# A change to a kernel

A Trainium2 kernel in raw Bass. Each change is traced through the code before it is run; then its result is given, and at the end why.

## The inputs

From the reference program:

~~~python
D_MODEL = 2048
BATCH = 1
SEQ = 256
DEPTH = 1
N_MIXERS = 2
EPS = 1e-6
ML_HEADS = 8
ML_DQK = 128
ML_DV = 256
ML_CHUNK = 64
GATE_CAP = 15.0
SW_HEADS = 32
SW_KV_HEADS = 4
SW_HEAD_DIM = 64
SW_WINDOW = 128
SW_BLOCK = 128
D_FF = 5632
CONV_WIDTH = 3
kernel_name = "hybrid_mlstm_swa_convffn_adaln"
_drawn_inputs = setup_inputs
def setup_inputs(seed: int = 0) -> dict:
    key = jax.random.key(seed)
    ks = jax.random.split(key, 24)
    D, F = D_MODEL, D_FF
    H = ML_HEADS
    ml_in = 2 * H * ML_DQK + 2 * H * ML_DV + 2 * H
    sw_in = (SW_HEADS + 2 * SW_KV_HEADS) * SW_HEAD_DIM
    def nrm(k, shape, scale):
        return jax.random.normal(k, shape, jnp.float32) * scale
    f_bias = jnp.linspace(3.0, 6.0, H, dtype=jnp.float32)
    gate_bias = jnp.concatenate([nrm(ks[4], (H,), 0.1), f_bias + nrm(ks[5], (H,), 0.1)])
    return {
        "x": nrm(ks[0], (BATCH, SEQ, D), 1.0),
        "c": nrm(ks[1], (BATCH, D), 1.0),
        "l0_w_mod": nrm(ks[2], (D, 6 * D), 0.5 * D ** -0.5),
        "l0_b_mod": nrm(ks[3], (6 * D,), 0.01),
        "l0_w_in": nrm(ks[6], (D, ml_in), D ** -0.5),
        "l0_gate_bias": gate_bias,
        "l0_h_norm": 1.0 + nrm(ks[7], (H * ML_DV,), 0.02),
        "l0_w_out": nrm(ks[8], (H * ML_DV, D), (H * ML_DV) ** -0.5),
        "l0_w_up": nrm(ks[9], (D, 2 * F), D ** -0.5),
        "l0_conv_w": nrm(ks[10], (CONV_WIDTH, 2 * F), CONV_WIDTH ** -0.5),
        "l0_conv_b": nrm(ks[11], (2 * F,), 0.01),
        "l0_w_down": nrm(ks[12], (F, D), F ** -0.5),
        "l1_w_mod": nrm(ks[13], (D, 6 * D), 0.5 * D ** -0.5),
        "l1_b_mod": nrm(ks[14], (6 * D,), 0.01),
        "l1_w_qkv": nrm(ks[15], (D, sw_in), D ** -0.5),
        "l1_q_norm": 1.0 + nrm(ks[16], (SW_HEAD_DIM,), 0.02),
        "l1_k_norm": 1.0 + nrm(ks[17], (SW_HEAD_DIM,), 0.02),
        "l1_sinks": nrm(ks[18], (SW_HEADS,), 1.0),
        "l1_w_out": nrm(ks[19], (SW_HEADS * SW_HEAD_DIM, D), (SW_HEADS * SW_HEAD_DIM) ** -0.5),
        "l1_w_up": nrm(ks[20], (D, 2 * F), D ** -0.5),
        "l1_conv_w": nrm(ks[21], (CONV_WIDTH, 2 * F), CONV_WIDTH ** -0.5),
        "l1_conv_b": nrm(ks[22], (2 * F,), 0.01),
        "l1_w_down": nrm(ks[23], (F, D), F ** -0.5),
    }
def setup_inputs(seed=0):
    import zlib
    import numpy as np
    out = dict(_drawn_inputs(seed))
    spreads = {}
    factors = {'l0_b_mod': 4.938, 'l0_h_norm': 78.974, 'l0_conv_b': 87.613}
    for name, (base, spread) in spreads.items():
        noise = np.random.default_rng([zlib.crc32(name.encode()), seed]).standard_normal(out[name].shape)
        drawn = base * np.exp(spread * noise) if base else spread * noise
        out[name] = __import__('jax').numpy.asarray(drawn.astype(out[name].dtype))
    for name, factor in factors.items():
        out[name] = (out[name] * factor).astype(out[name].dtype)
    return out
~~~

## The kernel

This version passes the check below. Parts that the changes do not touch are left out, as marked.

~~~python
import concourse.bass as bass
from concourse import mybir
from contextlib import ExitStack
def hybrid_mlstm_convffn_adaln_kernel(nc, x_d, c_d, w_mod, b_mod, w_in, gate_bias, h_norm, w_out,
                                      w_up, conv_w, conv_b, w_down, out_d):
    f32 = mybir.dt.float32
    f32r = mybir.dt.float32r
    ALU = mybir.AluOpType
    ACT = mybir.ActivationFunctionType
    ds = bass.ds
    P = 128
    SEQ, D = x_d.shape[1], x_d.shape[2]
    TB = SEQ // P
    KT = D // P
    H = gate_bias.shape[0] // 2
    DV = h_norm.shape[0] // H
    DK = (w_in.shape[1] - 2 * H * DV - 2 * H) // (2 * H)
    F = w_down.shape[0]
    FT = F // P
    COL_K, COL_V, COL_O, COL_G = H * DK, 2 * H * DK, 2 * H * DK + H * DV, 2 * H * DK + 2 * H * DV
    EPS, GATE_CAP = 1e-6, 15.0
    QUARTER = 512
# ... lines 23 to 26 left out
    U_V, U_HEAD, U_OUT = 0, 16, 48
# ... lines 28 to 43 left out
    Y_OUT, Y_DOWN = 0, [4, 8, 12]
    C_SH1, C_SC1, C_G1, C_SH2, C_SC2, C_G2 = (D * n for n in range(6))
    MOD_ORDER = [C_SC1, C_SH1, C_G1, C_SC2, C_SH2, C_G2]
    with ExitStack() as ctx:
        def sem(name):
            return ctx.enter_context(nc.semaphore(name))
        KB = 1024
        BASE = (nc.sbuf_base + 63) // 64 * 64
        def place(name, shape, offset, dt=f32):
            return nc.alloc_sbuf_tensor_at(name, shape, dt, offset=BASE + offset)
# ... lines 54 to 60 left out
        hm_hi = place("hm_hi", [P, KT, SEQ], 120 * KB, f32r)
        hm_lo = place("hm_lo", [P, KT, SEQ], 136 * KB, f32r)
        v = place("v", [P, TB, H * DV], 152 * KB)
        o_hi = place("o_hi", [P, KT * SEQ], 168 * KB, f32r)
        o_lo = place("o_lo", [P, KT * SEQ], 184 * KB, f32r)
        tail = 200 * KB
        xn = place("xn", [P, TB, D], 168 * KB)
        xnT = place("xnT", [P, KT, SEQ], 184 * KB)
        act_hi = place("act_hi", [P, 16 * SEQ], 152 * KB, f32r)
        act_lo = place("act_lo", [P, 16 * SEQ], 168 * KB, f32r)
# ... lines 71 to 97 stand in the diff
        ident = place("ident", [P, P], tail)
        ones = place("ones", [P, P], tail + 512)
        mask = place("mask", [P, SEQ], tail + KB)
        o_sig = place("o_sig", [P, 2 * SEQ], tail + 2 * KB)
        y_tmp = place("y_tmp", [P, TB, QUARTER], tail + 2 * KB)
        cT = place("cT", [P, KT], tail + 6144)
        hnT = place("hnT", [P, KT], tail + 6208)
        cvT = place("cvT", [P, 4 * 2 * FT], tail + 6272)
        scale_p = place("scale_p", [P, KT], tail + 7680)
        shift_p = place("shift_p", [P, KT], tail + 7744)
        a_em = place("a_em", [P, 4, H], tail + 7808)
# ... lines 109 to 114 stand in the diff
        sp_began, pool_began = sem("sp_began"), sem("pool_began")
        x_in = [sem(f"x_in{t}") for t in range(TB)]
        wg_in = sem("wg_in")
# ... lines 118 to 124 left out
        mod_done = sem("mod_done")
# ... lines 126 to 132 left out
        sc_made = sem("sc_made")
        sq_made = sem("sq_made")
        ms_made = sem("ms_made")
        rstd_made = sem("rstd_made")
# ... lines 137 to 146 stand in the diff
                                                    sem("nm_made"), sem("em_made"))
        aem_ready, aem_made = sem("aem_ready"), sem("aem_made")
        g_summed, g_bc_made = sem("g_summed"), sem("g_bc_made")
        a_free = sem("a_free")
# ... lines 151 to 153 left out
        exp_made, probs_made, pv_done = sem("exp_made"), sem("probs_made"), sem("pv_done")
        den_step, rden_made = sem("den_step"), sem("rden_made")
        h_ss_made, h_ms_made, h_rstd_made = sem("h_ss_made"), sem("h_ms_made"), sem("h_rstd_made")
        h_made, hT_ready, sig_made = sem("h_made"), sem("hT_ready"), sem("sig_made")
        gated_made, o_hi_made, o_made = sem("gated_made"), sem("o_hi_made"), sem("o_made")
        y_scaled = sem("y_scaled")
        x_added = sem("x_added")
# ... lines 161 to 173 left out
        def _(sp):
            def load(use, src, shape_k, plus=0):
                sp.wait_ge(raw_done, plus * 2 + 2 * use + 2)
                sp.sem_inc(sp_began, 1)
                dst = raw[:, use % 4, :].rearrange("p (k n) -> p k n", k=shape_k)
# ... lines 179 to 277 left out
        def _(pool):
# ... lines 279 to 287 left out
            nc.gpsimd.memset(ident[:], 0.0).then_inc(pool_step, 1)
# ... lines 289 to 298 left out
            def clear_acc(n):
                pool.wait_ge(colsum_done, n - 1)
                nc.gpsimd.memset(acc[:, n % 2, :], 0.0).then_inc(acc_cleared, 1)
                pool.wait_ge(acc_cleared, n + 1)
                col = MOD_ORDER[n]
# ... lines 304 to 329 stand in the diff
                         .then_inc(sig_made, 1)
                pool.wait_ge(h_ss_made, 2 * h + 2)
                pool.sem_inc(pool_began, 1)
                nc.gpsimd.tensor_scalar(h_ms, h_ss, 1.0 / DV, EPS, ALU.mult, ALU.add)\
                         .then_inc(h_ms_made, 1)
                pool.wait_ge(h_ms_made, h + 1)
                nc.gpsimd.tensor_tensor(h_rstd, h_ms, minus_half, ALU.pow)\
                         .then_inc(h_rstd_made, 1)
                pool.wait_ge(o_hi_made, h + 1)
# ... lines 339 to 348 stand in the diff
                    part = x[:, t, ds((yq % 4 + i) * QUARTER, QUARTER)]
                    nc.gpsimd.tensor_tensor(part, part, y_tmp[:, t, :], ALU.add).then_inc(x_added, 1)
            with pool.Fori(0, 4) as i:
                add_y(Y_OUT, i)
            rstd_of_x(1)
            clear_acc(5)
            for n, tiles in enumerate(CHUNKS):
                with pool.Fori(0, tiles // 2) as i:
                    for k in range(2):
                        pair = PAIR0[n] + k
                        unit = A_UP[n] + 2 * k + 1
                        part = ds((2 * i + k) * SEQ, SEQ)
                        pool.wait_ge(silu_made, 2 * i + pair + 1)
                        pool.wait_ge(a_free, 4 + 4 * i + unit + 1)
                        nc.gpsimd.tensor_tensor(act_full[:, k, :], conv_gate[:, k, :],
                                                conv_val[:, k, :], ALU.mult).then_inc(prod_made, 1)
# ... lines 365 to 372 left out
        def _(act):
            def split_hi(v, plus=0):
                if v >= 2 * N_UNITS:
                    return
                if v % 2 == 0:
                    act.wait_ge(raw_in[v // 2 % 4], 16 * (MODS_ALONE // 4 + v // 8 + 1) + 2 * plus)
                nc.scalar.activation(w_hi[:, v % 4, :],
                                     raw[:, v // 2 % 4, (v % 2) * HALF:(v % 2 + 1) * HALF],
                                     ACT.Copy).then_inc(w_hi_made, 1)
            def first_half(u, plus=0):
                act.wait_ge(half_done, 2 * u + 1 + plus)
                split_hi(2 * u + 4, plus)
            def second_half(u, plus=0):
                act.wait_ge(half_done, 2 * u + 2 + plus)
            def sums_of_squares():
                for t in range(TB):
                    nc.scalar.activation(xn[:, t, :], x[:, t, :], ACT.Square,
                                         accum_out=ss[:, t:t + 1]).then_inc(sq_made, 1)
            def normalise(n):
                act.wait_ge(rstd_made, n + 1)
                for t in range(TB):
                    nc.scalar.activation(xn[:, t, :], x[:, t, :], ACT.Copy,
                                         scale=rstd[:, t:t + 1]).then_inc(xn_made, 1)
            def copy_xT(n):
                for g in range(KT // 2):
                    act.wait_ge(xT_ready, n * KT // 2 + g + 1)
                    nc.scalar.activation(xnT[:, 2 * g:2 * g + 2, :].rearrange("p k t -> p (k t)"),
                                         ps[:, 4 + g % 4, :], ACT.Copy).then_inc(xT_copied, 1)
            def modulate_hi(n, first, last):
                for k in range(first, last):
                    nc.scalar.activation(hm_hi[:, k, :], xnT[:, k, :], ACT.Identity,
                                         bias=shift_p[:, k:k + 1], scale=scale_p[:, k:k + 1])\
                             .then_inc(hm_hi_made, 1)
# ... lines 406 to 426 left out
            def scale_shift(n, bank, out, plus_one):
                act.wait_ge(colsum_done, n + 1)
                if plus_one:
                    nc.scalar.activation(out[:], ps[:, bank, 0:KT], ACT.Copy, bias=1.0)\
                             .then_inc(sc_made, 1)
                else:
                    nc.scalar.activation(out[:], ps[:, bank, 0:KT], ACT.Copy).then_inc(sc_made, 1)
            scale_shift(0, 0, scale_p, True)
            scale_shift(1, 1, shift_p, False)
            act.wait_ge(sc_made, 2)
# ... lines 437 to 439 left out
            with act.Fori(0, 2) as i:
                for r in range(8):
                    first_half(U_V + r, 16 * i)
                    second_half(U_V + r, 16 * i)
                    if r % 4 == 3:
                        for t in range(TB):
                            nc.scalar.activation(v[:, t, ds((2 * i + r // 4) * QUARTER, QUARTER)],
                                                 ps[:, 2 * (r // 4) + t, :], ACT.Copy)\
# ... lines 448 to 455 stand in the diff
                    nc.scalar.activation(g_bc[:, b * QUARTER:(b + 1) * QUARTER], ps[:, 4 + b, :],
                                         ACT.Copy).then_inc(a_free, 1)
            copy_g_bc(0)
            first_half(U_HEAD)
# ... lines 460 to 476 stand in the diff
            split_hi(2 * U_HEAD + 7)
            act.wait_ge(nm_made, 1)
            nc.scalar.activation(em_row[:], neg_m[:], ACT.Exp).then_inc(em_made, 1)
# ... lines 480 to 488 stand in the diff
                second_half(u, plus)
                act.wait_ge(gated_made, 2 * h + 2)
                nc.scalar.activation(o_sig[:, 0:SEQ], ps[:, 6, 0:SEQ], ACT.Tanh, scale=0.5)\
                         .then_inc(a_free, 1)
                split_hi(2 * u + 5, plus)
                act.wait_ge(gaps_made, 2 * h + 2)
                nc.scalar.activation(weights[:], weights[:], ACT.Exp, scale=-1.0).then_inc(exp_made, 1)
                first_half(u + 1, plus)
                second_half(u + 1, plus)
                nc.scalar.activation(o_sig[:, SEQ:2 * SEQ], ps[:, 7, 0:SEQ], ACT.Tanh, scale=0.5)\
                         .then_inc(a_free, 1)
                split_hi(2 * u + 7, plus)
# ... lines 501 to 507 stand in the diff
                    first_half(u + 2, plus)
                    second_half(u + 2, plus)
# ... lines 510 to 519 stand in the diff
            nc.scalar.preload_act_table_set("exp_and_others")
# ... lines 521 to 540 stand in the diff
                        u, pair = U_UP[n] + r, PAIR0[n] + r // 2
                        a = A_UP[n] + r
                        dst = (conv_val if r % 2 else conv_gate)[:, r // 2, :]
                        col = 2 * i + (FT if r % 2 else 0) + pair
                        first_half(u, 8 * i)
                        if r % 2:
                            act.wait_ge(a_free, 4 * i + 4 + a)
# ... lines 548 to 551 left out
                        nc.scalar.activation(dst, ps[:, 4 + r, 0:SEQ], ACT.Identity,
                                             bias=cvT[:, ds(col + 3 * 2 * FT, 1)],
                                             scale=cvT[:, ds(col + 2 * 2 * FT, 1)])\
# ... lines 555 to 571 left out
        def _(dve):
            def split_lo(v, plus=0):
                if v >= 2 * N_UNITS:
                    return
                dve.wait_ge(w_hi_made, v + 1 + plus)
                nc.vector.tensor_tensor(w_lo[:, v % 4, :],
                                        raw[:, v // 2 % 4, (v % 2) * HALF:(v % 2 + 1) * HALF],
                                        w_hi[:, v % 4, :].bitcast(f32), ALU.subtract)\
                         .then_inc(raw_done, 1)
            def add_mod(m, tile, plus=0):
                chunk, k = m // KT, m - MODS_ALONE
                dve.wait_ge(acc_ready[chunk % 2], 16 * (chunk // 2))
                dve.wait_ge(mod_in[m % 2], 16 * (k // 2 + 1) + 8 * plus)
                dve.wait_ge(mod_done, k + 2 + plus)
                part = acc[:, chunk % 2, :]
                nc.vector.scalar_tensor_tensor(out=part, in0=mod_raw[:, m % 2, :],
                                               scalar=cT[:, ds(tile, 1)], in1=part,
                                               op0=ALU.mult, op1=ALU.add).then_inc(mod_done, 1)
# ... lines 590 to 613 left out
            nc.vector.tensor_scalar(gate_b15, gate_b, 1.0 / GATE_CAP, None, ALU.mult)\
                     .then_inc(gb_scaled, 1)
            dve.wait_ge(sc_made, 2)
            for g in range(4):
                modulate_lo(0, 4 * g, 4 * g + 4)
                split_lo(g)
            with dve.Fori(0, 2) as i:
                for r in range(8):
# ... lines 622 to 629 stand in the diff
                     .then_inc(b_made, 1)
            dve.wait_ge(b_made, 1)
            nc.vector.scalar_tensor_tensor(out=a_row[:], in0=th_i[:], scalar=GATE_CAP, in1=neg_b[:],
                                           op0=ALU.mult, op1=ALU.add).then_inc(a_made, 1)
            dve.wait_ge(a_made, 1)
            nc.vector.tensor_tensor_scan(m_row[:], a_row[:], a_row[:], 0.0, ALU.max, ALU.max)\
# ... lines 636 to 644 stand in the diff
                else:
                    u, m, plus, mplus = U_HEAD + 2, 3 * KT, 8 * h, 2 * h
                dve.wait_ge(scores_made, h + 1)
                nc.vector.tensor_scalar(m_sel[:], m_row[:], ident[0:H, ds(h, 1)], None, ALU.mult)\
                         .then_inc(m_sel_made, 1)
                split_lo(2 * u + 4, plus)
# ... lines 651 to 653 left out
                nc.vector.scalar_tensor_tensor(out=weights[:, 0:SEQ], in0=ps[:, 0, 0:SEQ],
                                               scalar=a_em[:, 0, ds(h, 1)], in1=mask[:, 0:SEQ],
                                               op0=ALU.subtract, op1=ALU.max).then_inc(gaps_made, 1)
                nc.vector.scalar_tensor_tensor(out=weights[:, SEQ:SEQ + P], in0=ps[:, 0, P:SEQ],
                                               scalar=a_em[:, 1, ds(h, 1)], in1=mask[:, 0:P],
                                               op0=ALU.subtract, op1=ALU.max).then_inc(gaps_made, 1)
                dve.wait_ge(exp_made, h + 1)
                dve.wait_ge(pv_done, h + 1)
                nc.vector.scalar_tensor_tensor(out=probs[:], in0=ps[:, 1, 0:SEQ + P],
                                               scalar=float(DK) ** -0.5, in1=weights[:],
                                               op0=ALU.mult, op1=ALU.mult).then_inc(probs_made, 1)
                split_lo(2 * u + 6, plus)
                split_lo(2 * u + 7, plus)
                dve.wait_ge(pv_done, h + 2)
                den = ps[:, 2:4, DV]
                nc.vector.tensor_scalar(neg_den, den, -1.0, None, ALU.mult).then_inc(den_step, 1)
# ... lines 670 to 672 left out
                nc.vector.tensor_tensor(den_max, den_abs,
                                        a_em[:, 2:4, ds(h, 1)].rearrange("p a o -> p (a o)"),
                                        ALU.max).then_inc(den_step, 1)
                dve.wait_ge(den_step, 3 * h + 3)
                nc.vector.reciprocal(rden, den_max).then_inc(rden_made, 1)
                if not last:
# ... lines 679 to 685 stand in the diff
                    split_lo(2 * u + 9, plus)
# ... lines 687 to 721 stand in the diff
                with dve.Fori(0, tiles // 2) as i:
                    for r in range(4):
# ... lines 724 to 748 left out
                gates = 4 + A_G2 + 4
# ... lines 750 to 764 left out
        def _(pe):
            mm = nc.tensor.matmul
            def a_unit(u, a, plus=0, aplus=0, need=None):
                pe.wait_ge(a_free, a + 1 + aplus)
                out = ps[:, 4 + a % 4, 0:SEQ]
                for half in range(2):
# ... lines 771 to 774 left out
                    for j in range(KT // 2):
# ... lines 776 to 780 left out
                        last = mm(out, lo, hm_hi[:, k, :], start=False, stop=(k == KT - 1))
                    last.then_inc(half_done, 1)
            def b_unit(u, banks, group, groups, act_hi3, act_lo3, plus=0):
                for half in range(2):
                    v = 2 * u + half
                    pe.wait_ge(raw_done, RAW0 + v + 1 + plus)
                    for j in range(2):
                        k = 4 * group + 2 * half + j
                        first, final = k == 0, k == 4 * groups - 1
                        hi = w_hi[:, v % 4, j * QUARTER:(j + 1) * QUARTER]
                        lo = w_lo[:, v % 4, j * QUARTER:(j + 1) * QUARTER]
                        for t in range(TB):
                            out = ps[:, banks + t, :]
                            s_hi = act_hi3[:, k, t * P:(t + 1) * P]
                            s_lo = act_lo3[:, k, t * P:(t + 1) * P]
                            mm(out, s_hi, hi, start=first, stop=False)
                            mm(out, s_hi, lo, start=False, stop=False)
                            last = mm(out, s_lo, hi, start=False, stop=final)
                    last.then_inc(half_done, 1)
            def column_sums(n, bank):
                for k in range(KT):
                    last = mm(ps[:, bank, k:k + 1], acc[:, n % 2, k * P:(k + 1) * P], ones[:, 0:1],
                              start=True, stop=True)
                last.then_inc(colsum_done, 1)
            def gate_rows(n, g):
                for b in range(4):
                    last = mm(ps[:, 4 + b, :], ones[:], acc[:, n % 2, b * QUARTER:(b + 1) * QUARTER],
                              start=True, stop=True)
                    last.then_inc(g_summed, 1)
# ... lines 810 to 819 stand in the diff
                            last = nc.tensor.transpose(
                                ps[:, 4 + g % 4, j * SEQ + t * P:j * SEQ + (t + 1) * P],
                                xn[:, t, k * P:(k + 1) * P], ident[:])
                    last.then_inc(xT_ready, 1)
            pe.wait_ge(consts_made, 4)
            pe.wait_ge(silu_c, 1)
            nc.tensor.transpose(ps[:, 0, 0:KT], c_rows[:], ident[0:KT, 0:KT]).then_inc(params_T, 1)
            pe.wait_ge(hn_in, 16)
            nc.tensor.transpose(ps[:, 1, 0:KT], hn_rows[:], ident[0:KT, 0:KT]).then_inc(params_T, 1)
            pe.wait_ge(cv_in, 32)
            for j in range(4):
                last = nc.tensor.transpose(ps[:, 2, j * 2 * FT:(j + 1) * 2 * FT], cv_rows[:, j, :],
                                           ident[0:2 * FT, 0:2 * FT])
            last.then_inc(params_T, 1)
# ... lines 834 to 839 left out
            pe.wait_ge(sc_made, 2)
            pe.wait_ge(params_made, 3)
            with pe.Fori(0, 2) as i:
                for r in range(8):
                    if r % 4 == 0:
# ... lines 845 to 871 stand in the diff
                for t in range(TB):
                    c0 = (2 * j + t) * H
                    last = mm(ps[:, 0, c0:c0 + H], row[:, t * P:(t + 1) * P], ident[0:H, 0:H],
# ... lines 875 to 880 stand in the diff
                else:
                    u, a, plus, aplus = U_HEAD + 2, A_HEAD + 2, 8 * h, 4 * h
                a_unit(u, a, plus, aplus)
                pe.wait_ge(m_sel_made, h + 1)
                pe.wait_ge(gated_made, 2 * h + 2)
                mm(ps[:, 0, 0:SEQ], ones[0:H, :], m_sel[:], start=True, stop=True)
                pe.wait_ge(probs_made, h + 1)
                pe.wait_ge(a_free, 4 * h + 6)
# ... lines 889 to 893 left out
                pe.wait_ge(h_made, 2 * h + 2)
                vcol = ds(DV * h, DV)
                mm(ps[:, 2, 0:DV], probs[:, 0:P], v[:, 0, vcol], start=True, stop=True)
                mm(ps[:, 2, DV:DV + 1], probs[:, 0:P], ones[:, 0:1], start=True, stop=True)
                mm(ps[:, 3, 0:DV], probs[:, P:SEQ], v[:, 0, vcol], start=True, stop=False)
                mm(ps[:, 3, 0:DV], probs[:, SEQ:SEQ + P], v[:, 1, vcol], start=False, stop=True)
# ... lines 900 to 916 stand in the diff
                head(h, False)
# ... lines 918 to 937 stand in the diff
                    for r in range(4):
                        a_unit(U_UP[n] + r, A_UP[n] + r, 8 * i, 4 * i, need=KT)
                if n == 0:
                    pe.wait_ge(mod_done, 2 + 4 * KT)
                    pe.wait_ge(a_free, 4 + A_G2)
                    gate_rows(5, 1)
                groups = tiles // 4
                if tiles == 16:
                    with pe.Fori(0, 2) as i:
                        for r in range(8):
                            if r % 4 == 0:
                                pe.wait_ge(y_scaled, 4 * i + 2 * (Y_DOWN[n] + r // 4) + 2)
                            pe.wait_ge(pair_done, 2 + PAIR0[n] + 4 * (r % 4) + 4)
                            b_unit(U_DOWN[n] + r, 2 * (r // 4), r % 4, 4, act_hi3, act_lo3, 16 * i)
                else:
                    for r in range(tiles):
                        quarter, group = r // groups, r % groups
                        if group == 0:
                            pe.wait_ge(y_scaled, 2 * (Y_DOWN[n] + quarter) + 2)
# ... lines 957 to 977 left out
~~~

## The check

Each version is built for the chip and then run in the instruction-level simulator with its race detector on. The run must end, and the outputs must be finite and agree with the reference within bounds. A version can fail by a data race, a semaphore race, a deadlock, NaN or inf, wrong values, a read of memory that it has not written, or a refusal by the build. The simulator fills memory that was never written with NaN and refuses most reads of bytes that still belong to an earlier tile.

## Change 1, to the kernel above

~~~diff
--- before.py
+++ after.py
@@ -71,27 +71,30 @@
         c_rows = place("c_rows", [KT, P], 96 * KB)
         hn_rows = place("hn_rows", [KT, P], 96 * KB + 512)
         cv_rows = place("cv_rows", [2 * FT, 4, P], 97 * KB)
-        wg_raw = place("wg_raw", [P, KT * 2 * H], 168 * KB)
-        wg_hi = place("wg_hi", [P, KT, 2 * H], 169 * KB, f32r)
-        wg_lo = place("wg_lo", [P, KT, 2 * H], 170 * KB, f32r)
-        g_sb = place("g_sb", [P, TB, 2 * H], 171 * KB)
-        th_i = place("th_i", [H, SEQ], 172 * KB)
-        th_f = place("th_f", [H, SEQ], 173 * KB)
-        exp_f = place("exp_f", [H, SEQ], 174 * KB)
-        neg_lf = place("neg_lf", [H, SEQ], 175 * KB)
-        neg_b = place("neg_b", [H, SEQ], 176 * KB)
-        a_row = place("a_row", [H, SEQ], 177 * KB)
-        neg_m = place("neg_m", [H, SEQ], 178 * KB)
-        em_row = place("em_row", [H, SEQ], 179 * KB)
-        ones_row = place("ones_row", [H, SEQ], 180 * KB)
+        F_COL = 64
+        wg_hi = place("wg_hi", [P, KT, P], 168 * KB, f32r)
+        wg_lo = place("wg_lo", [P, KT, P], 176 * KB, f32r)
+        wg_raw = place("wg_raw", [P, KT, 2 * H], 202 * KB)
+        ones_row = place("ones_row", [H, SEQ], 203 * KB)
+        f_row = place("f_row", [H, SEQ], 168 * KB)
+        th_i = place("th_i", [H, SEQ], 169 * KB)
+        th_f = place("th_f", [H, SEQ], 170 * KB)
+        exp_f = place("exp_f", [H, SEQ], 171 * KB)
+        neg_lf = place("neg_lf", [H, SEQ], 172 * KB)
+        neg_b = place("neg_b", [H, SEQ], 173 * KB)
+        a_row = place("a_row", [H, SEQ], 174 * KB)
+        neg_m = place("neg_m", [H, SEQ], 175 * KB)
+        em_row = place("em_row", [H, SEQ], 176 * KB)
         kT = place("kT", [P, SEQ], 80 * KB)
         qT = place("qT", [P, SEQ], 81 * KB)
         weights = place("weights", [P, 384], 82 * KB)
         probs = place("probs", [P, 384], 82 * KB + 1536)
-        m_row = place("m_row", [H, SEQ], 85 * KB)
+        m_row = place("m_row", [H, SEQ], tail + 4 * KB)
         m_sel = place("m_sel", [H, SEQ], 82 * KB)
         h_tok = place("h_tok", [P, TB, DV], 82 * KB)
         gated = place("gated", [P, 2 * SEQ], 86 * KB)
+        h_tok_last = place("h_tok_last", [P, TB, DV], 120 * KB)
+        gated_last = place("gated_last", [P, 2 * SEQ], 122 * KB)
         conv_gate = place("conv_gate", [P, 2, SEQ], 80 * KB)
         conv_val = place("conv_val", [P, 2, SEQ], 82 * KB)
         act_full = place("act_full", [P, 2, SEQ], 84 * KB)
@@ -109,6 +112,7 @@
         small = place("small", [P, 13, TB], tail + 7936)
         (ss, ms, rstd, neg_den, den_abs, den_max, rden, h_ss, h_ms, h_rstd, minus_half) = (
             small[:, n, :] for n in range(11))
+        ss_quarter = place("ss_quarter", [P, TB, 4], 160 * KB)
         gate_b, gate_b15 = small[0:H, 11, :], small[0:H, 12, :]
         ps = ctx.enter_context(nc.psum_tensor("ps", [P, 8, 512], f32))
         c_in, hn_in, cv_in, gb_in = sem("c_in"), sem("hn_in"), sem("cv_in"), sem("gb_in")
@@ -137,10 +141,12 @@
         xn_made = sem("xn_made")
         xT_ready = sem("xT_ready")
         xT_copied = sem("xT_copied")
+        xn_made_v, xT_copied_v = sem("xn_made_v"), sem("xT_copied_v")
+        ss_summed = sem("ss_summed")
         hm_hi_made, hm_full, hm_made = sem("hm_hi_made"), sem("hm_full"), sem("hm_made")
         v_copied = sem("v_copied")
-        wg_hi_made, wg_made = sem("wg_hi_made"), sem("wg_made")
-        g_ready, g_copied, g_rows = sem("g_ready"), sem("g_copied"), sem("g_rows")
+        wg_cleared, wg_hi_made, wg_made = sem("wg_cleared"), sem("wg_hi_made"), sem("wg_made")
+        g_ready, f_copied = sem("g_ready"), sem("f_copied")
         gb_scaled = sem("gb_scaled")
         th_made, ef_made, lf_made = sem("th_made"), sem("ef_made"), sem("lf_made")
         b_made, a_made, m_made, nm_made, em_made = (sem("b_made"), sem("a_made"), sem("m_made"),
@@ -304,26 +310,33 @@
                 pool.dma_start(acc[0:1, n % 2, :], b_mod[col:col + D].rearrange("(a n) -> a n", a=1))\
                     .then_inc(acc_ready[n % 2], 16)
             def rstd_of_x(n):
-                pool.wait_ge(sq_made, TB * (n + 1))
+                if n:
+                    pool.wait_ge(ss_summed, 1)
+                else:
+                    pool.wait_ge(sq_made, TB)
                 nc.gpsimd.tensor_scalar(ms, ss, 1.0 / D, EPS, ALU.mult, ALU.add)\
                          .then_inc(ms_made, 1)
                 pool.wait_ge(ms_made, n + 1)
                 nc.gpsimd.tensor_tensor(rstd, ms, minus_half, ALU.pow).then_inc(rstd_made, 1)
             rstd_of_x(0)
             pool.wait_ge(xT_ready, KT // 2)
-            pool.dma_start(wg_raw[:].rearrange("p (k n) -> p k n", k=KT),
-                           w_in[:, COL_G:COL_G + 2 * H].rearrange("(k p) n -> p k n", p=P))\
+            pool.dma_start(wg_raw[:], w_in[:, COL_G:COL_G + 2 * H].rearrange("(k p) n -> p k n", p=P))\
                 .then_inc(wg_in, 16)
             nc.gpsimd.memset(ones_row[:], 1.0).then_inc(consts_made, 1)
             pool.wait_ge(wg_in, 16)
-            wg_hi2 = wg_hi[:].rearrange("p k n -> p (k n)")
-            nc.gpsimd.tensor_copy(wg_hi2, wg_raw[:]).then_inc(wg_hi_made, 1)
-            pool.wait_ge(wg_hi_made, 1)
-            nc.gpsimd.tensor_tensor(wg_lo[:].rearrange("p k n -> p (k n)"), wg_raw[:],
-                                    wg_hi2.bitcast(f32), ALU.subtract).then_inc(wg_made, 1)
+            for part in (wg_hi, wg_lo):
+                nc.gpsimd.memset(part[:].bitcast(f32), 0.0).then_inc(wg_cleared, 1)
+            pool.wait_ge(wg_cleared, 2)
+            for j in range(2):
+                cols = slice(j * F_COL, j * F_COL + H)
+                src = wg_raw[:, :, j * H:(j + 1) * H]
+                nc.gpsimd.tensor_copy(wg_hi[:, :, cols], src).then_inc(wg_hi_made, 1)
+                pool.wait_ge(wg_hi_made, j + 1)
+                nc.gpsimd.tensor_tensor(wg_lo[:, :, cols], src, wg_hi[:, :, cols].bitcast(f32),
+                                        ALU.subtract).then_inc(wg_made, 1)
             clear_acc(2)
             clear_acc(3)
-            def head(h):
+            def head(h, gated):
                 pool.wait_ge(a_free, 4 + A_HEAD + 4 * h + 4)
                 pool.sem_inc(pool_began, 1)
                 nc.gpsimd.tensor_scalar(o_sig[:], o_sig[:], 0.5, 0.5, ALU.mult, ALU.add)\
@@ -339,10 +352,12 @@
                 nc.gpsimd.tensor_tensor(o_lo[:, ds(2 * SEQ * h, 2 * SEQ)], gated[:],
                                         o_hi[:, ds(2 * SEQ * h, 2 * SEQ)].bitcast(f32),
                                         ALU.subtract).then_inc(o_made, 1)
-            with pool.Fori(0, H) as h:
-                head(h)
-            pool.wait_ge(o_made, H + 1)
+            with pool.Fori(0, H - 1) as h:
+                head(h, gated)
+            pool.wait_ge(pv_done, H + 1)
+            pool.wait_ge(o_made, H)
             clear_acc(4)
+            head(H - 1, gated_last)
             def add_y(yq, i=0):
                 for t in range(TB):
                     pool.wait_ge(y_scaled, 4 + 2 * (yq + i) + t + 1)
@@ -448,8 +463,19 @@
                                      .then_inc(v_copied, 1)
                     split_hi(2 * (U_V + r) + 5, 16 * i)
             act.wait_ge(g_ready, 1)
-            nc.scalar.activation(g_sb[:].rearrange("p t n -> p (t n)"), ps[:, 0, 0:TB * 2 * H],
-                                 ACT.Copy).then_inc(g_copied, 1)
+            nc.scalar.activation(f_row[:], ps[F_COL:F_COL + H, 0, 0:SEQ], ACT.Copy)\
+                     .then_inc(f_copied, 1)
+            act.wait_ge(gb_scaled, 1)
+            nc.scalar.activation(th_i[:], ps[0:H, 0, 0:SEQ], ACT.Tanh, bias=gate_b15[:, 0:1],
+                                 scale=1.0 / GATE_CAP).then_inc(th_made, 1)
+            act.wait_ge(f_copied, 1)
+            nc.scalar.activation(th_f[:], f_row[:], ACT.Tanh, bias=gate_b15[:, 1:2],
+                                 scale=1.0 / GATE_CAP).then_inc(th_made, 1)
+            act.wait_ge(th_made, 2)
+            nc.scalar.activation(exp_f[:], th_f[:], ACT.Exp, scale=-GATE_CAP).then_inc(ef_made, 1)
+            act.wait_ge(ef_made, 1)
+            nc.scalar.activation(neg_lf[:], exp_f[:], ACT.Ln, bias=ones_row[:, 0:1])\
+                     .then_inc(lf_made, 1)
             def copy_g_bc(n):
                 for b in range(4):
                     act.wait_ge(g_summed, 4 * n + b + 1)
@@ -460,17 +486,6 @@
             second_half(U_HEAD)
             nc.scalar.activation(kT[:], ps[:, 4, 0:SEQ], ACT.Copy).then_inc(a_free, 1)
             split_hi(2 * U_HEAD + 5)
-            act.wait_ge(g_rows, 1)
-            act.wait_ge(gb_scaled, 1)
-            nc.scalar.activation(th_i[:], ps[0:H, 1, 0:SEQ], ACT.Tanh, bias=gate_b15[:, 0:1],
-                                 scale=1.0 / GATE_CAP).then_inc(th_made, 1)
-            nc.scalar.activation(th_f[:], ps[0:H, 1, SEQ:2 * SEQ], ACT.Tanh, bias=gate_b15[:, 1:2],
-                                 scale=1.0 / GATE_CAP).then_inc(th_made, 1)
-            act.wait_ge(th_made, 2)
-            nc.scalar.activation(exp_f[:], th_f[:], ACT.Exp, scale=-GATE_CAP).then_inc(ef_made, 1)
-            act.wait_ge(ef_made, 1)
-            nc.scalar.activation(neg_lf[:], exp_f[:], ACT.Ln, bias=ones_row[:, 0:1])\
-                     .then_inc(lf_made, 1)
             first_half(U_HEAD + 1)
             second_half(U_HEAD + 1)
             nc.scalar.activation(qT[:], ps[:, 5, 0:SEQ], ACT.Copy).then_inc(a_free, 1)
@@ -480,9 +495,13 @@
             act.wait_ge(aem_ready, 1)
             nc.scalar.activation(a_em[:].rearrange("p a h -> p (a h)"), ps[:, 0, 0:4 * H], ACT.Copy)\
                      .then_inc(aem_made, 1)
+            def o_hi_of(h, src):
+                act.wait_ge(gated_made, 2 * h + 4)
+                nc.scalar.activation(o_hi[:, ds(2 * SEQ * h, 2 * SEQ)], src[:], ACT.Copy)\
+                         .then_inc(o_hi_made, 1)
             def head(h, last):
                 if last:
-                    h, u, a, plus = H - 1, U_HEAD + 2 + 4 * (H - 1), 0, 0
+                    h, u, plus = H - 1, U_HEAD + 2 + 4 * (H - 1), 0
                 else:
                     u, plus = U_HEAD + 2, 8 * h
                 first_half(u, plus)
@@ -501,7 +520,8 @@
                 act.wait_ge(rden_made, h + 1)
                 act.wait_ge(h_made, 2 * h + 2)
                 for t in range(TB):
-                    nc.scalar.activation(h_tok[:, t, :], ps[:, 2 + t, 0:DV], ACT.Square,
+                    nc.scalar.activation((h_tok_last if last else h_tok)[:, t, :],
+                                         ps[:, 2 + t, 0:DV], ACT.Square,
                                          scale=rden[:, t:t + 1], accum_out=h_ss[:, t:t + 1])\
                              .then_inc(h_ss_made, 1)
                 if not last:
@@ -510,10 +530,8 @@
                     nc.scalar.activation(kT[:], ps[:, 4, 0:SEQ], ACT.Copy).then_inc(a_free, 1)
                     split_hi(2 * u + 9, plus)
                     first_half(u + 3, plus)
-                act.wait_ge(gated_made, 2 * h + 4)
-                nc.scalar.activation(o_hi[:, ds(2 * SEQ * h, 2 * SEQ)], gated[:], ACT.Copy)\
-                         .then_inc(o_hi_made, 1)
                 if not last:
+                    o_hi_of(h, gated)
                     second_half(u + 3, plus)
                     nc.scalar.activation(qT[:], ps[:, 5, 0:SEQ], ACT.Copy).then_inc(a_free, 1)
                     split_hi(2 * u + 11, plus)
@@ -521,20 +539,40 @@
             with act.Fori(0, H - 1) as h:
                 head(h, False)
             head(H - 1, True)
-            scale_shift(3, 1, scale_p, True)
             nc.scalar.preload_act_table_set("silu_and_others")
-            with act.Fori(0, 2) as i:
-                for r in range(8):
-                    first_half(U_OUT + r, 16 * i)
-                    second_half(U_OUT + r, 16 * i)
-                    split_hi(2 * (U_OUT + r) + 5, 16 * i)
-            act.wait_ge(x_added, 2 + 2 * 4)
-            sums_of_squares()
-            normalise(1)
-            copy_xT(1)
+            def squares(q):
+                act.wait_ge(x_added, 2 + 2 * q + 2)
+                if q:
+                    act.wait_ge(sq_made, TB + 2 * q)
+                for t in range(TB):
+                    nc.scalar.activation(v[:, 0, t * QUARTER:(t + 1) * QUARTER], x[:, t, q * QUARTER:(q + 1) * QUARTER],
+                                         ACT.Square, accum_out=ss_quarter[:, t, q:q + 1])\
+                             .then_inc(sq_made, 1)
+            for r in range(16):
+                first_half(U_OUT + r)
+                if r == 2:
+                    o_hi_of(H - 1, gated_last)
+                    scale_shift(3, 5, scale_p, True)
+                if r in (5, 9, 13):
+                    squares(r // 4 - 1)
+                second_half(U_OUT + r)
+                split_hi(2 * (U_OUT + r) + 5)
+            squares(3)
             scale_shift(4, 0, shift_p, False)
+            act.wait_ge(rstd_made, 2)
+            for q in range(4):
+                nc.scalar.activation(xn[:, 0, q * QUARTER:(q + 1) * QUARTER],
+                                     x[:, 0, q * QUARTER:(q + 1) * QUARTER], ACT.Copy,
+                                     scale=rstd[:, 0:1]).then_inc(xn_made, 1)
+            for g in range(0, KT // 2, 2):
+                act.wait_ge(xT_ready, KT // 2 + g + 1)
+                nc.scalar.activation(xnT[:, 2 * g:2 * g + 2, :].rearrange("p k t -> p (k t)"),
+                                     ps[:, 4 + g % 4, :], ACT.Copy).then_inc(xT_copied, 1)
             act.wait_ge(sc_made, 4)
-            modulate_hi(1, 0, KT)
+            for g in range(KT // 2):
+                if g % 2:
+                    act.wait_ge(xT_copied_v, g // 2 + 1)
+                modulate_hi(1, 2 * g, 2 * g + 2)
             for n, tiles in enumerate(CHUNKS):
                 with act.Fori(0, tiles // 2) as i:
                     for r in range(4):
@@ -622,8 +660,6 @@
                     split_lo(2 * (U_V + r) + 4, 16 * i)
                     add_mod(2 * KT + r, 8 * i + r, 8 * i)
                     split_lo(2 * (U_V + r) + 5, 16 * i)
-            split_lo(2 * U_HEAD + 4)
-            split_lo(2 * U_HEAD + 5)
             dve.wait_ge(lf_made, 1)
             dve.wait_ge(consts_made, 5)
             nc.vector.tensor_tensor_scan(neg_b[:], ones_row[:], neg_lf[:], 0.0, ALU.mult, ALU.add)\
@@ -636,9 +672,19 @@
                      .then_inc(m_made, 1)
             dve.wait_ge(m_made, 1)
             nc.vector.tensor_tensor(neg_m[:], neg_b[:], m_row[:], ALU.subtract).then_inc(nm_made, 1)
-            split_lo(2 * U_HEAD + 6)
-            split_lo(2 * U_HEAD + 7)
+            for k in range(4, 8):
+                split_lo(2 * U_HEAD + k)
             dve.wait_ge(aem_made, 1)
+            def gate_h(h, dst, bank):
+                dve.wait_ge(hT_ready, h + 1)
+                dve.wait_ge(sig_made, h + 1)
+                dve.wait_ge(o_made, h + 1)
+                for j in range(2):
+                    nc.vector.scalar_tensor_tensor(out=dst[:, j * SEQ:(j + 1) * SEQ],
+                                                   in0=ps[:, bank, j * SEQ:(j + 1) * SEQ],
+                                                   scalar=hnT[:, ds(2 * h + j, 1)],
+                                                   in1=o_sig[:, j * SEQ:(j + 1) * SEQ],
+                                                   op0=ALU.mult, op1=ALU.mult).then_inc(gated_made, 1)
             def head(h, last):
                 if last:
                     h, u, m, plus, mplus = H - 1, U_HEAD + 2 + 4 * (H - 1), 4 * KT - 2, 0, 0
@@ -679,7 +725,7 @@
                     split_lo(2 * u + 8, plus)
                 dve.wait_ge(h_rstd_made, h + 1)
                 for t in range(TB):
-                    nc.vector.tensor_scalar(h_tok[:, t, :], ps[:, 2 + t, 0:DV], rden[:, t:t + 1],
+                    nc.vector.tensor_scalar((h_tok_last if last else h_tok)[:, t, :], ps[:, 2 + t, 0:DV], rden[:, t:t + 1],
                                             h_rstd[:, t:t + 1], ALU.mult, ALU.mult)\
                              .then_inc(h_made, 1)
                 if not last:
@@ -687,35 +733,44 @@
                 add_mod(m + 1, 2 * h + 1, mplus)
                 if not last:
                     split_lo(2 * u + 10, plus)
-                dve.wait_ge(hT_ready, h + 1)
-                dve.wait_ge(sig_made, h + 1)
-                dve.wait_ge(o_made, h + 1)
-                for j in range(2):
-                    nc.vector.scalar_tensor_tensor(out=gated[:, j * SEQ:(j + 1) * SEQ],
-                                                   in0=ps[:, 0, j * SEQ:(j + 1) * SEQ],
-                                                   scalar=hnT[:, ds(2 * h + j, 1)],
-                                                   in1=o_sig[:, j * SEQ:(j + 1) * SEQ],
-                                                   op0=ALU.mult, op1=ALU.mult).then_inc(gated_made, 1)
+                if not last:
+                    gate_h(h, gated, 0)
                 if not last:
                     split_lo(2 * u + 11, plus)
             with dve.Fori(0, H - 1) as h:
                 head(h, False)
             head(H - 1, True)
-            def scale_y(yq, unit_end, gates, i=0, plus=0):
+            def scale_y(yq, unit_end, gates, i=0, plus=0, bank=None):
+                bank = 2 * (yq % 2) if bank is None else bank
                 dve.wait_ge(half_done, 2 * unit_end + 2 + plus)
                 dve.wait_ge(a_free, gates)
                 for t in range(TB):
                     dve.wait_ge(x_added, 2 * (yq + i) + t + 1)
-                    nc.vector.tensor_tensor(y_tmp[:, t, :], ps[:, 2 * (yq % 2) + t, :],
+                    nc.vector.tensor_tensor(y_tmp[:, t, :], ps[:, bank + t, :],
                                             g_bc[:, ds((yq % 4 + i) * QUARTER, QUARTER)], ALU.mult)\
                              .then_inc(y_scaled, 1)
-            with dve.Fori(0, 2) as i:
-                for r in range(8):
-                    split_lo(2 * (U_OUT + r) + 4, 16 * i)
-                    add_mod(4 * KT + r, 8 * i + r, 8 * i)
-                    if r % 4 == 3:
-                        scale_y(Y_OUT + r // 4, U_OUT + r, 4, 2 * i, 16 * i)
-                    split_lo(2 * (U_OUT + r) + 5, 16 * i)
+            for r in range(16):
+                split_lo(2 * (U_OUT + r) + 4)
+                if r:
+                    add_mod(4 * KT + r - 1, r - 1)
+                if r == 15:
+                    add_mod(5 * KT - 1, KT - 1)
+                if r % 4 == 3:
+                    scale_y(Y_OUT + r // 4, U_OUT + r, 4, bank=2 * (r // 4))
+                split_lo(2 * (U_OUT + r) + 5)
+                if r == 1:
+                    gate_h(H - 1, gated_last, 4)
+            dve.wait_ge(sq_made, TB + 4 * TB)
+            nc.vector.reduce_sum(ss, ss_quarter[:], mybir.AxisListType.X).then_inc(ss_summed, 1)
+            dve.wait_ge(rstd_made, 2)
+            for q in range(4):
+                nc.vector.tensor_scalar(xn[:, 1, q * QUARTER:(q + 1) * QUARTER],
+                                        x[:, 1, q * QUARTER:(q + 1) * QUARTER], rstd[:, 1:2], None,
+                                        ALU.mult).then_inc(xn_made_v, 1)
+            for g in range(1, KT // 2, 2):
+                dve.wait_ge(xT_ready, KT // 2 + g + 1)
+                nc.vector.tensor_copy(xnT[:, 2 * g:2 * g + 2, :].rearrange("p k t -> p (k t)"),
+                                      ps[:, 4 + g % 4, :]).then_inc(xT_copied_v, 1)
             dve.wait_ge(sc_made, 4)
             modulate_lo(1, 0, KT)
             for n, tiles in enumerate(CHUNKS):
@@ -810,10 +865,18 @@
                 pe.wait_ge(g_summed, 4 * g + 4)
                 mm(ps[:, 3, 0:1], ones[:], ones[:, 0:1], start=True, stop=True).then_inc(colsum_done, 1)
             def transpose_x(n):
-                pe.wait_ge(xn_made, TB * (n + 1))
                 for g in range(KT // 2):
-                    if n * KT // 2 + g >= 4:
-                        pe.wait_ge(xT_copied, n * KT // 2 + g - 3)
+                    if n == 0:
+                        pe.wait_ge(xn_made, TB)
+                        if g >= 4:
+                            pe.wait_ge(xT_copied, g - 3)
+                    else:
+                        pe.wait_ge(xn_made, TB + g // 2 + 1)
+                        pe.wait_ge(xn_made_v, g // 2 + 1)
+                        if g >= 4 and g % 2 == 0:
+                            pe.wait_ge(xT_copied, KT // 2 + g // 2 - 1)
+                        elif g >= 4:
+                            pe.wait_ge(xT_copied_v, g // 2 - 1)
                     for j in range(2):
                         for t in range(TB):
                             k = 2 * g + j
@@ -845,27 +908,19 @@
                         pe.wait_ge(v_copied, 4 * i + 2 * (r // 4) + 2)
                     pe.wait_ge(hm_made, 4 * (r % 4) + 4)
                     b_unit(U_V + r, 2 * (r // 4), r % 4, 4, hm_hi, hm_lo, 16 * i)
-            pe.wait_ge(wg_made, 1)
+            pe.wait_ge(wg_made, 2)
             pe.wait_ge(v_copied, 4 + 6)
-            for t in range(TB):
-                for k in range(KT):
-                    out = ps[:, 0, t * 2 * H:(t + 1) * 2 * H]
-                    tok = slice(t * P, (t + 1) * P)
-                    mm(out, hm_hi[:, k, tok], wg_hi[:, k, :], start=(k == 0), stop=False)
-                    mm(out, hm_hi[:, k, tok], wg_lo[:, k, :], start=False, stop=False)
-                    last = mm(out, hm_lo[:, k, tok], wg_hi[:, k, :], start=False, stop=(k == KT - 1))
+            out = ps[:, 0, 0:SEQ]
+            for k in range(KT):
+                mm(out, wg_hi[:, k, :], hm_hi[:, k, :], start=(k == 0), stop=False)
+                mm(out, wg_hi[:, k, :], hm_lo[:, k, :], start=False, stop=False)
+                last = mm(out, wg_lo[:, k, :], hm_hi[:, k, :], start=False, stop=(k == KT - 1))
             last.then_inc(g_ready, 1)
             pe.wait_ge(mod_done, 2 + KT)
             pe.wait_ge(xT_copied, KT // 2)
             pe.wait_ge(v_copied, 4 + 8)
             gate_rows(2, 0)
             a_unit(U_HEAD, A_HEAD)
-            pe.wait_ge(g_copied, 1)
-            for j in range(2):
-                for t in range(TB):
-                    last = mm(ps[0:H, 1, j * SEQ + t * P:j * SEQ + (t + 1) * P],
-                              g_sb[:, t, j * H:(j + 1) * H], ident[:], start=True, stop=True)
-            last.then_inc(g_rows, 1)
             a_unit(U_HEAD + 1, A_HEAD + 1)
             pe.wait_ge(em_made, 1)
             for j, row in ((0, a_row), (1, em_row)):
@@ -875,6 +930,13 @@
                               start=True, stop=True)
             last.then_inc(aem_ready, 1)
             pe.wait_ge(aem_made, 1)
+            def transpose_h(h, src, bank):
+                pe.wait_ge(h_made, 2 * h + 4)
+                for j in range(2):
+                    for t in range(TB):
+                        last = nc.tensor.transpose(ps[:, bank, j * SEQ + t * P:j * SEQ + (t + 1) * P],
+                                                   src[:, t, j * P:(j + 1) * P], ident[:])
+                last.then_inc(hT_ready, 1)
             def head(h, last_head):
                 if last_head:
                     h, u, a, plus, aplus = H - 1, U_HEAD + 2 + 4 * (H - 1), A_HEAD + 2 + 4 * (H - 1), 0, 0
@@ -900,17 +962,9 @@
                 mm(ps[:, 3, DV:DV + 1], probs[:, P:SEQ], ones[:, 0:1], start=True, stop=False)
                 mm(ps[:, 3, DV:DV + 1], probs[:, SEQ:SEQ + P], ones[:, 0:1], start=False, stop=True)\
                     .then_inc(pv_done, 1)
-                if last_head:
-                    pe.wait_ge(mod_done, 2 + 2 * KT)
-                    column_sums(3, 1)
-                else:
+                if not last_head:
                     a_unit(u + 2, a + 2, plus, aplus)
-                pe.wait_ge(h_made, 2 * h + 4)
-                for j in range(2):
-                    for t in range(TB):
-                        last = nc.tensor.transpose(ps[:, 0, j * SEQ + t * P:j * SEQ + (t + 1) * P],
-                                                   h_tok[:, t, j * P:(j + 1) * P], ident[:])
-                last.then_inc(hT_ready, 1)
+                    transpose_h(h, h_tok, 0)
                 if not last_head:
                     a_unit(u + 3, a + 3, plus, aplus)
             with pe.Fori(0, H - 1) as h:
@@ -918,20 +972,25 @@
             head(H - 1, True)
             o_hi3 = o_hi[:].rearrange("p (k t) -> p k t", k=KT)
             o_lo3 = o_lo[:].rearrange("p (k t) -> p k t", k=KT)
-            pe.wait_ge(o_made, H + 1)
-            pe.wait_ge(sc_made, 3)
-            with pe.Fori(0, 2) as i:
-                for r in range(8):
-                    if r % 4 == 0:
-                        pe.wait_ge(y_scaled, 4 * i + 2 * (Y_OUT + r // 4) + 2)
-                    b_unit(U_OUT + r, 2 * (r // 4), r % 4, 4, o_hi3, o_lo3, 16 * i)
-            pe.wait_ge(y_scaled, 4 + 6)
+            for r in range(16):
+                if r == 2:
+                    transpose_h(H - 1, h_tok_last, 4)
+                    pe.wait_ge(mod_done, 2 + 2 * KT)
+                    column_sums(3, 5)
+                if r == 8:
+                    pe.wait_ge(a_free, 4 + 4 * H)
+                    pe.wait_ge(gated_made, 2 * H + 2)
+                    pe.wait_ge(sc_made, 3)
+                pe.wait_ge(o_made, 1 + 2 * (r % 4) + 2)
+                b_unit(U_OUT + r, 2 * (r // 4), r % 4, 4, o_hi3, o_lo3)
+            pe.wait_ge(y_scaled, 4 + 2)
             pe.wait_ge(mod_done, 2 + 3 * KT)
             column_sums(4, 0)
             transpose_x(1)
             act_hi3 = act_hi[:].rearrange("p (k t) -> p k t", k=16)
             act_lo3 = act_lo[:].rearrange("p (k t) -> p k t", k=16)
-            pe.wait_ge(xT_copied, KT)
+            pe.wait_ge(xT_copied, KT // 2 + KT // 4)
+            pe.wait_ge(xT_copied_v, KT // 4)
             pe.wait_ge(sc_made, 4)
             for n, tiles in enumerate(CHUNKS):
                 with pe.Fori(0, tiles // 2) as i:
~~~

### Trace

1. The hunks, in order.
- Placement: `wg_hi`/`wg_lo` grow to [P,16,128], `wg_raw` and `ones_row` go to 202/203 KB, the row tiles to 168–177 KB, `m_row` to tail+4 KB. `h_tok_last`, `gated_last` and `ss_quarter` are new.
- Semaphores: `xn_made_v`, `xT_copied_v`, `ss_summed`, `wg_cleared`, `f_copied` arrive.
- Pool: `rstd_of_x(1)` waits `ss_summed`, `wg` is padded, the last head is peeled after `clear_acc(4)`.
- ACT: gate rows come from `ps[0:H,0]` and `ps[64:72,0]`. The OUT loop is unrolled with `squares`, and `scale_shift(4, 0, ...)` moves ahead of the xnT copies. Normalising and copying are shared with DVE.
- DVE: splits move, `gate_h` and the reduce are new, and it makes half of xn/xnT.
- PE: gates become weight-stationary, the last transpose uses bank 4, sums use bank 5, OUT uses banks 0–7.

2. Placement. `wg_hi` is 16*128*4 = 8192 B, 168–176 KB, and `wg_lo` is 176–184 KB, both over `xn`. Pool waits `xT_ready, KT // 2` first, so the transposes have read xn. The rows at 168–177 KB are first written after `g_ready`. `wg_raw` (1 KB) and `ones_row` (1 KB) lie under `o_sig`. The `g_ready` and `nm_made` chains precede those Tanh writes. `m_row` at 204–205 KB meets only `y_tmp[:,1]`, written long after the last `m_sel`. Placement closes.

3. Gates. `wg` columns 0–7 and 64–71 are filled after `wg_cleared` reaches 2, and `wg_made` reaches 2, as PE asks. The output is 128 partitions by 256 columns, inside bank 0. `f_row` reads partitions 64–71, a quadrant start, into 0–7, and the Tanh on it waits `f_copied`. `v_copied` 10 frees banks 0–1. Does moving `split_lo(36)` and `split_lo(37)` later starve PE? Units U_HEAD and U_HEAD+1 use v = 32..35, already split in the V loop. No cycle.

4. `a_free` origin: `scale_y(..., 4)` guards g_bc, and four g_bc copies make 4, so the count starts at 0. After eight heads it is 4+32 = 36 = `4 + 4 * H`. PE's wait before r=8 (banks 4,5) is therefore exact. Banks 4 and 5 at r=2 last held kT/qT, whose copies are covered by `4 * h + 6`.

5. Last head. Pool leaves its loop at `o_made` = 8 = H (the old wait H+1 after eight heads implies one seed). `pv_done` reaches 9. `clear_acc(4)` asks `colsum_done` 3, given by gate_rows. PE runs r=0,1 and then transposes into bank 4. DVE at the end of r=1 gates from it, ACT at r=2 makes o_hi after its first half, and PE r=3 waits `o_made` 1+6+2 = 9. DVE's r=0,1 splits already feed PE units 2 and 3. No cycle. `h_tok_last` and `gated_last` overlay hm_hi, whose last reading units precede PV on PE.

6. OUT arithmetic. r=0 uses bank 0: its DVE readers precede `probs_made`. r=4 uses banks 2,3: PE has waited `h_made` at r=2, and DVE's h_tok reads come after ACT's squares. `scale_y` reads bank 2*(r//4), as `b_unit` writes. `add_mod` gives 4KT+0..14 for r=1..15, then 4KT+15, so `mod_done` ends at 2+3*KT. The SP lines are left out, so mod loading order is not judged.

7. Sums. `squares(q)` waits `x_added` 4, 6, 8, 10 and its own `sq_made` 2+2q before rewriting the junk in `v[:,0]`. DVE waits 10, reduces [P,2,4] to [P,2], and Pool waits `ss_summed`. xn overlays o_hi only after all units. Closed.

8. transpose_x(1). Quarter q of xn holds k = 4q..4q+3, that is g = 2q, 2q+1. The waits TB+g//2+1 and g//2+1 match. For g=4: `xT_copied` 8+1. For g=6: 8+2. For g=5: `xT_copied_v` 1. For g=7: 2. ACT reads banks 4 and 6, DVE 5 and 7. No bank conflict.

9. ACT's own read of xnT. Before, `copy_xT(1)` preceded `scale_shift(4, 0, shift_p, False)`, so `act.wait_ge(sc_made, 4)` waited for an ACT instruction issued after all copies. Now scale_shift comes before rstd, so `sc_made` is already 4 ahead of the copies. Which wait orders ACT's copies with ACT's modulate? The copy of g=0 gives `xT_copied` 9, PE's g=4 waits it, and ACT waits `xT_ready` 13: closed. The copy of g=2 gives 10, PE's g=6 waits it, ACT waits `xT_ready` 15: closed. The copies of g=4 and g=6 give 11 and 12. Only PE's later `pe.wait_ge(xT_copied, KT // 2 + KT // 4)` asks for 12, and nothing from it returns to ACT before modulate.

10. `modulate_hi(1, 8, 10)` and `modulate_hi(1, 12, 14)` read those bytes. The loop waits `xT_copied_v` only for odd g. DVE's copy of g=7 hangs on `xT_ready` 16, whose PE chain contains `xT_copied` 10 and no more. The body of `modulate_hi` has no wait. The Trainium skill's VectorE page measures a stale ScalarE accumulator output without a semaphore, and its programming rules say same-engine waits are often required. It also reports that one intervening DVE op removed the stale read, and several ACT instructions stand between here, so real data may be right. The kernel itself waits on its own engine at `f_copied`, `th_made`, `sq_made` and `wg_hi_made`, which suggests that the detector asks for such an edge.

11. DVE's reads of xnT in `modulate_lo` lie in left-out lines. If they begin after `hm_hi_made`, both engines' copies are covered, and no verdict rests on them.

12. Weighing. Counts, banks, overlays and the peeled head hold. The one opening is the ACT copy of g=4 and g=6 followed by ACT's read with no semaphore path. It exists on every schedule, and values would probably remain right. The forecast is a data race report on xnT, with a real chance of a pass if engine order is accepted over that distance.

Verdict before the run: it fails with a data race (chance of passing: 45 in 100).

### Result

The version failed with a data race.

~~~text
RaceCondition: Single-core race (core 0)
READ(xnT_62) without proper synchronization with prior op WRITE(xnT_62) which is Activation instruction #271, but this READ is only synchronized with Activation instructions through #270.
Prior Instruction I-1767 : ACT Activation wait:S[xT_ready]>=13 out=[dt.float32@xnT_62_set+2048:[[4096, 128], [1, 512]]] in=[dt.float32@ps_set+2048:[[4096, 128], [1, 512]], 0, 1, 0] func=ActivationFunctionType.Copy  update:S[xT_copied]++1
Current Instruction I-1781 : ACT Activation out=[dt.float32r@hm_hi_56_set+2048:[[4096, 128], [1, 256]]] in=[dt.float32@xnT_62_set+2048:[[4096, 128], [1, 256]], dt.float32@shift_p_103_set+8:[[16, 128], [1, 1]], dt.float32@scale_p_102_set+8:[[16, 128], [1, 1]], 0] func=ActivationFunctionType.Identity  update:S[hm_hi_made]++1
~~~

## Trying a fix

Steps 9 and 10: ACT #271 is the g=4 copy, counted by `xT_copied` 11; I-1781 is `modulate_hi(1, 8, 10)`. A wait for 12 covers g=4 and g=6. DVE's `modulate_lo(1, 0, KT)` lost the same shelter when `scale_shift(4, ...)` moved, so it likely needs both counts.

~~~diff
--- before.py
+++ after.py
@@ -570,4 +570,5 @@
                                      ps[:, 4 + g % 4, :], ACT.Copy).then_inc(xT_copied, 1)
             act.wait_ge(sc_made, 4)
+            act.wait_ge(xT_copied, KT // 2 + KT // 4)
             for g in range(KT // 2):
                 if g % 2:
@@ -773,4 +774,6 @@
                                       ps[:, 4 + g % 4, :]).then_inc(xT_copied_v, 1)
             dve.wait_ge(sc_made, 4)
+            dve.wait_ge(xT_copied, KT // 2 + KT // 4)
+            dve.wait_ge(xT_copied_v, KT // 4)
             modulate_lo(1, 0, KT)
             for n, tiles in enumerate(CHUNKS):
~~~

Eight copies of the first pass and four of the second make `xT_copied` 12, and DVE's four make `xT_copied_v` 4, so both waits name final counts and every xnT copy precedes its readers. All copies are issued before either wait, and PE's transposes need nothing later, so no cycle arises. The remaining risk is a fault in the feed-forward part that the race hid; a pass is likelier. Chance of passing: 82 in 100.

The patched version passed the check.

The pass fits the cause: of the added waits only ACT's wait for 12 can close the reported pair, since no increment that follows DVE's new waits comes back to ACT before `modulate_hi(1, 8, 10)`. The patched version was not run on a chip. ACT now waits for 12 before g=0, more order than needed: `modulate_hi(1, 0, 2)` can no longer overlap the ends of the later copies. DVE's waits guess at left-out lines, and no run tested them alone. "All copies are issued before either wait" holds per engine: DVE may reach its wait before ACT's copies are issued.

## Why change 1 failed

The rule that decides the case comes from the message: a read needs proper synchronization with the write even when both are ACT instructions, and there a semaphore path or an explicit drain gives it. Before the change `act.wait_ge(sc_made, 4)` gave it, because `scale_shift(4, 0, shift_p, False)` stood after `copy_xT(1)`.

Harm on a chip is unclear: the Trainium skill's VectorE page measured stale reads between consecutive instructions and one intervening DVE op removed them, while nine ACT instructions stand between this pair. That case was not run.

The trace in hindsight. The forecast was right, and steps 9 and 10 decided it. The result settles step 10's doubt, worded "suggests that the detector asks for such an edge": it does, even across several ACT instructions. The g=6 copy and `modulate_hi(1, 12, 14)` lack the same edge by the code, though the run stopped at g=4. The seed of `o_made` in step 5 was inferred, and step 6 left the SP loads open; the patched version keeps both as they were and passed. Step 11 left `modulate_lo` open, and the run does not settle it, because the patched version puts waits in front of it.

To carry over. When a change moves an instruction whose semaphore a later wait uses, on its own engine or on another, list every earlier write that wait used to cover, and find for each the increment that still reaches the reading engine before the read.
